# A change to a kernel

A Trainium2 kernel in raw Bass. Each change is traced through the code before it is run; then its result is given, and at the end why.

## The inputs

From the reference program:

~~~python
D_MODEL = 2048
BATCH = 1
SEQ = 256
DEPTH = 2
HEAD_DIM = 128
ATTN_WIDTH = D_MODEL // 2
N_HEADS_A = ATTN_WIDTH // HEAD_DIM
IDX_HEADS = 16
IDX_DIM = 64
INDEX_TOPK = 256
Q_BLOCK = 128
REL_BUCKETS = 32
REL_MAX_DIST = 128
CONV_CH = D_MODEL // 2
CONV_WIDTH = 31
POOL_WINDOWS = (2, 4, 8, 16)
POOL_GROUPS = len(POOL_WINDOWS)
POOL_CH = D_MODEL // POOL_GROUPS
N_GROUPS = 4
EXPERTS_PER_GROUP = 4
N_EXPERTS = N_GROUPS * EXPERTS_PER_GROUP
EXPERT_FF = D_MODEL // 4
INNER_TOPK = 2
IN_SPLITS = (ATTN_WIDTH, HEAD_DIM, HEAD_DIM, IDX_HEADS * IDX_DIM, IDX_DIM, IDX_HEADS, 2 * CONV_CH)
IN_WIDTH = sum(IN_SPLITS)
MIX_WIDTH = ATTN_WIDTH + CONV_CH
N_EVEN = (DEPTH + 1) // 2
N_ODD = DEPTH // 2
NORM_EPS = 1e-6
kernel_name = "dsa_conformer_pool_hmoe_hybrid"
_drawn_inputs = setup_inputs
def setup_inputs(seed: int = 0) -> dict:
    key = jax.random.key(seed)
    ks = jax.random.split(key, 24)
    def nrm(k, shape, scale):
        return jax.random.normal(k, shape, jnp.float32) * scale
    def gain(k, shape):
        return 1.0 + 0.05 * jax.random.normal(k, shape, jnp.float32)
    return {
        "x": nrm(ks[0], (BATCH, SEQ, D_MODEL), 1.0),
        "rel_bias": nrm(ks[1], (REL_BUCKETS, N_HEADS_A), 0.5),
        "mix_norm_e": gain(ks[2], (N_EVEN, D_MODEL)),
        "w_in_e": nrm(ks[3], (N_EVEN, D_MODEL, IN_WIDTH), D_MODEL ** -0.5),
        "q_norm_e": gain(ks[4], (N_EVEN, HEAD_DIM)),
        "k_norm_e": gain(ks[5], (N_EVEN, HEAD_DIM)),
        "conv_w_e": nrm(ks[6], (N_EVEN, CONV_WIDTH, CONV_CH), CONV_WIDTH ** -0.5),
        "conv_b_e": nrm(ks[7], (N_EVEN, CONV_CH), 0.02),
        "conv_ln_g_e": gain(ks[8], (N_EVEN, CONV_CH)),
        "conv_ln_b_e": nrm(ks[9], (N_EVEN, CONV_CH), 0.02),
        "w_out_e": nrm(ks[10], (N_EVEN, MIX_WIDTH, D_MODEL), MIX_WIDTH ** -0.5),
        "mix_norm_o": gain(ks[11], (N_ODD, D_MODEL)),
        "pool_w_o": nrm(ks[12], (N_ODD, POOL_GROUPS, POOL_CH, POOL_CH), POOL_CH ** -0.5),
        "pool_scale_o": gain(ks[13], (N_ODD, D_MODEL)),
        "ffn_norm": gain(ks[14], (DEPTH, D_MODEL)),
        "router_group_w": nrm(ks[15], (DEPTH, D_MODEL, N_GROUPS), D_MODEL ** -0.5),
        "router_group_b": nrm(ks[16], (DEPTH, N_GROUPS), 0.01),
        "router_expert_w": nrm(ks[17], (DEPTH, D_MODEL, N_EXPERTS), D_MODEL ** -0.5),
        "router_expert_b": nrm(ks[18], (DEPTH, N_EXPERTS), 0.01),
        "w_gate": nrm(ks[19], (DEPTH, N_EXPERTS, D_MODEL, EXPERT_FF), D_MODEL ** -0.5),
        "w_up": nrm(ks[20], (DEPTH, N_EXPERTS, D_MODEL, EXPERT_FF), D_MODEL ** -0.5),
        "w_down": nrm(ks[21], (DEPTH, N_EXPERTS, EXPERT_FF, D_MODEL), EXPERT_FF ** -0.5),
    }
def setup_inputs(seed=0):
    import zlib
    import numpy as np
    out = dict(_drawn_inputs(seed))
    spreads = {}
    factors = {'q_norm_e': 2.822,
     'k_norm_e': 2.755,
     'conv_ln_b_e': 3.107,
     'router_group_b': 3.613,
     'router_expert_b': 4.706}
    for name, (base, spread) in spreads.items():
        noise = np.random.default_rng([zlib.crc32(name.encode()), seed]).standard_normal(out[name].shape)
        drawn = base * np.exp(spread * noise) if base else spread * noise
        out[name] = __import__('jax').numpy.asarray(drawn.astype(out[name].dtype))
    for name, factor in factors.items():
        out[name] = (out[name] * factor).astype(out[name].dtype)
    return out
~~~

## The kernel

This version passes the check below. Parts that the changes do not touch are left out, as marked.

~~~python
from contextlib import ExitStack
import numpy as np
import concourse.bass as bass
from concourse import mybir
ALU = mybir.AluOpType
ACT = mybir.ActivationFunctionType
F32 = mybir.dt.float32
I32 = mybir.dt.int32
F32R = mybir.dt.float32r
X = mybir.AxisListType.X
P = 128
D = 2048
SEQ = 256
NT = SEQ // P
KC = D // P
HEADS, HD = 8, 128
# ... lines 17 to 20 left out
CC = CCH // P
PAD = TAPS - 1
WINDOWS = (2, 4, 8, 16)
NG, EPG = 4, 4
# ... lines 25 to 33 left out
IK0 = 2304
GA0 = 2384
# ... lines 36 to 42 stand in the diff
ROUND = NG * EPG * 12
PASS_BLOCKS = EPG * 12
# ... lines 45 to 50 left out
V_CB, V_LG, V_LB, V_QN, V_KN = 0, CC, 2 * CC, 3 * CC, 3 * CC + 1
# ... lines 52 to 65 left out
JOBS = mixer0_jobs()
JOB_AT = {name: i for i, (name, _) in enumerate(JOBS)}
BANKS = dict(JOBS)
# ... lines 69 to 73 left out
def owner_before(name, bank):
    before = [n for n, banks in JOBS[:JOB_AT[name]] if bank in banks]
# ... lines 76 to 81 left out
def build(nc, a):
    x_in, out = a["x"], a["out"]
    ctx = ExitStack()
    with ctx:
        def sb(name, shape, dt=F32):
            return ctx.enter_context(nc.sbuf_tensor(name, shape, dt))
        def sem(name):
            return ctx.enter_context(nc.semaphore(name))
        x_sb = sb("x_sb", [P, NT, D])
        xn = sb("xn", [P, NT * D])
        split_hi = sb("split_hi", [P, SPLITS, HALF], F32R)
        split_lo = sb("split_lo", [P, SPLITS, HALF], F32R)
        cat = sb("cat", [P, 4 * D], F32R)
        ring = sb("ring", [P, RING, BLK])
# ... lines 96 to 108 stand in the diff
        before = const_sb[:, P:2 * P]
        slot_no = const_sb[:, 2 * P:3 * P]
# ... lines 111 to 117 stand in the diff
            assert at + n <= WORK, (at, n)
            flat = work[:, at:at + n]
            if len(shape) == 2:
                flat = flat.rearrange("p (a b) -> p a b", b=shape[1])
# ... lines 122 to 127 stand in the diff
        conv, o = cut(o, CC, SEQ)
        iqT, o = cut(o, CC, SEQ)
        ikT, o = cut(o, SEQ)
        kT, o = cut(o, SEQ)
        v_sb, o = cut(o, NT, P)
        k_sb, o = cut(o, NT, P)
# ... lines 134 to 140 stand in the diff
        ksq, o = cut(o, 8)
        hsq, o = cut(o, NT, HEADS)
        hms, o = cut(o, NT, HEADS)
        hrs, o = cut(o, NT, HEADS)
# ... lines 145 to 152 stand in the diff
        mean_sb = il_relu[:, 0, 0:SEQ]
        rvar = top8[:, 0, 0:NT]
# ... lines 155 to 163 stand in the diff
            return [cat[:, at + i * a * b:at + (i + 1) * a * b].rearrange("p (a b) -> p a b", b=b) for i in range(2)]
        hT = cat_cut(0, KC, SEQ)
        convT = cat_cut(0, CC, SEQ)
        attnT = cat_cut(2 * D, HEADS, SEQ)
        dT = cat_cut(0, KC, SEQ)
# ... lines 169 to 181 stand in the diff
        pick, o3 = cut(o3, NT, P)
        comb_now, o3 = cut(o3, NT, EPG)
        comb_slot, o3 = cut(o3, EPG)
        lgt, o3 = cut(o3, NT, 20)
# ... lines 186 to 200 left out
        assert o3 <= GAIN_AT
        vec_rows = conv.rearrange("p a b -> p (a b)")[:, 0:3 * P].rearrange("p (a b) -> p a b", a=3)
        one_hot = conv.rearrange("p a b -> p (a b)")[0:BUCKETS, 512:1024]
        rel_sb = conv.rearrange("p a b -> p (a b)")[0:BUCKETS, 1024:1024 + HEADS]
        bias_row = conv.rearrange("p a b -> p (a b)")[0:HEADS, 1536:2048]
        npass_i = sb("npass_i", [P, 4], I32)
        ps = ctx.enter_context(nc.psum_tensor("ps", [P, 8, 512], F32))
        bias_dram = nc.dram_tensor("bias_dram", [HEADS, 512], F32, kind="Internal").ap()
        DVE_CHUNKS = ((0, 1), (4, 5))
        POOL_CHUNKS, SHARED_CHUNKS = (3, 2), (6, 7)
# ... lines 211 to 220 stand in the diff
        x_stored = sem("x_stored")
        down_started = sem("down_started")
# ... lines 223 to 229 left out
        xn_done = sem("xn_done")
# ... lines 231 to 266 left out
        mixer_in = [sem(f"mixer_in{s}") for s in range(RING)]
# ... lines 268 to 276 left out
        gain_in = sem("gain_in")
# ... lines 278 to 284 left out
        for l in range(2):
            moe.append({n: sem(f"{n}_{l}") for n in (
# ... lines 287 to 290 left out
            moe[l]["in"] = [sem(f"moe_in{l}_{s}") for s in range(RING)]
# ... lines 292 to 296 left out
        def kvi_block(kq):
            def parts(slot):
                out = []
                for h in range(2):
                    rows = slice(4 * kq + 2 * h, 4 * kq + 2 * h + 2)
                    mid, end = h * HALF + 2 * KVW, h * HALF + 2 * (KVW + IKW)
# ... lines 303 to 327 left out
        def unit_done(eng, l, p, e, kind):
            eng.wait_ge(moe[l]["used"], p * (2 * PASS_BLOCKS) + (8 * (UNITS.index((e, kind)) + 1) + SPLITS))
        def moe_slot(l, j):
            return (MOE0[l] + j) % RING
        def wait_for_job(eng, name):
            if name in STREAM_END:
                eng.wait_ge(mixer_used, STREAM_END[name])
            else:
                eng.wait_ge(job_done, job_number(name))
# ... lines 337 to 339 left out
        def emptied(name):
# ... lines 341 to 343 left out
            return {"a": (u_done, i + 1), "g": (th_done, i + 1), "flip": (bias_out, 1), "kvi": (k_scaled, 2), "iq": (iq_out, i + 1),
                    "kT": (kT_out, 1), "il": (relu_done, i + 1), "q": (qn_done, 2 * i + 2), "qT": (qT_out, i + 1),
# ... lines 346 to 351 stand in the diff
            for t in range(NT):
                sp.dma_start(x_sb[:, t, :], x_in[0, t * P:(t + 1) * P, :]).then_inc(x_loaded[t], 16)
            sp.dma_start(gain, a["mix_norm_e"].partition_broadcast(P)).then_inc(gain_in, 16)
            def small_loads():
                for dst, name in ((rel_sb, "rel_bias"), (one_hot, "one_hot")):
                    sp.dma_start(dst, a[name]).then_inc(rows_in, 16)
                row = lambda name, n: a[name][0].rearrange("(c p) -> c p", p=P)
                for at, src, n in ((V_CB, row("conv_b_e", CC), CC), (V_LG, row("conv_ln_g_e", CC), CC),
                                   (V_LB, row("conv_ln_b_e", CC), CC), (V_QN, a["q_norm_e"], 1),
                                   (V_KN, a["k_norm_e"], 1)):
                    sp.dma_start(vec_rows[at:at + n, 0, :], src).then_inc(rows_in, 16)
# ... lines 363 to 377 stand in the diff
                    small_loads()
                if b >= RING:
                    sp.wait_ge(mixer_lo, 2 * (b - RING + 1))
                for dst, src in parts(s):
                    sp.dma_start(dst, src).then_inc(mixer_in[s], 16)
            def load_moe(l, g, j):
                sp.dma_start(ring[:, moe_slot(l, j):moe_slot(l, j) + 1, :], moe_source(l, g, j)) \
                    .then_inc(moe[l]["in"][moe_slot(l, j)], 16)
            def stream_round(l, base):
                split = moe[l]["lo"]
                with sp.Fori(0, NG - 1) as g:
                    for j in range(RING, PASS_BLOCKS):
                        sp.wait_ge(split, g * (2 * PASS_BLOCKS) + 2 * (base + j - RING + 1))
                        if UNITS[j // 4] == (0, "d") and j % 4 == 0:
                            sp.sem_inc(down_started, 1)
                        load_moe(l, g, j)
                    for j in range(RING):
                        sp.wait_ge(split, g * (2 * PASS_BLOCKS) + 2 * (base + PASS_BLOCKS + j - RING + 1))
                        load_moe(l, g + 1, j)
                for j in range(RING, PASS_BLOCKS):
                    sp.wait_ge(split, 2 * ((NG - 1) * PASS_BLOCKS + base + j - RING + 1))
                    load_moe(l, NG - 1, j)
            for l in range(2):
                for j in range(RING):
                    owner = MOE0[l] + j - RING
                    if l == 0:
                        sp.wait_ge(mixer_lo, 2 * (owner + 1))
                    elif owner < POOL0:
                        sp.wait_ge(moe[0]["lo"], splits_more + 2 * (owner - MOE0[0] + 1))
                    else:
                        sp.wait_ge(pool_lo, 2 * (owner - POOL0 + 1))
                    load_moe(l, 0, j)
                stream_round(l, 0)
                sp.wait_ge(moe[l]["route_done"], 1)
                more = sp.value_load(npass_i[0:1, 2 * l + 1:2 * l + 2], min_val=0, max_val=NG)
                with sp.If(more > 0):
                    for j in range(RING):
                        sp.wait_ge(moe[l]["lo"], 2 * (ROUND + j - RING + 1))
                        load_moe(l, 0, j)
                    stream_round(l, ROUND)
                if l == 0:
                    splits_more = more * (2 * PASS_BLOCKS)
                    for g in range(NG):
                        sp.wait_ge(moe[0]["lo"], splits_more + 2 * (ROUND - RING + g + 1))
# ... lines 422 to 424 left out
                else:
                    for i in range(8):
                        t, b = i // 4, i % 4
                        sp.wait_ge(moe[1]["x_moved"], more * 8 + (8 * (NG - 1) + i + 2))
                        cols = slice(b * 512, (b + 1) * 512)
                        sp.dma_start(out[0, t * P:(t + 1) * P, cols], x_sb[:, t, cols]).then_inc(x_stored, 16)
            sp.wait_ge(x_stored, 16 * 8)
        @block.gpsimd
        def _(pool):
            def root(i):
# ... lines 435 to 438 left out
                nc.gpsimd.tensor_tensor(rstd[:, i], meansq[:, i], minus_half[:, 0:NT], ALU.pow) \
                    .then_inc(rstd_done, 1)
            def head_root(n, dst, tmp, src, width):
                nc.gpsimd.tensor_scalar(tmp, src, 1.0 / HD, EPS, ALU.mult, ALU.add).then_inc(head_ms, 1)
                pool.wait_ge(head_ms, n + 1)
                nc.gpsimd.tensor_tensor(dst, tmp, minus_half[:, 0:width], ALU.pow).then_inc(head_rs, 1)
# ... lines 445 to 447 left out
            def step(ins):
                ins.then_inc(pool_step, 1)
# ... lines 450 to 456 stand in the diff
                for w in range(first, last):
                    if w + 1 < last:
                        if w > first:
                            pool.wait_ge(pool_step, steps[0])
# ... lines 461 to 467 stand in the diff
            pool.wait_ge(vec_out, 1)
            for i in range(2):
                convolve(POOL_CHUNKS[0], 16 * i, (16, TAPS)[i])
                for t in range(NT):
                    pool.wait_ge(hsq_done, NT * i + t + 1)
                    heads = slice(4 * i, 4 * i + 4)
                    head_root(1 + NT * i + t, hrs[:, t, heads], hms[:, t, heads], hsq[:, t, heads], 4)
            convolve(POOL_CHUNKS[1], 0, TAPS)
            for n in range(SHARED_TAPS):
# ... lines 477 to 480 left out
                before = conv[:, c, :] if w else vec_sb[:, V_CB + c:V_CB + c + 1].to_broadcast([P, SEQ])
                step(nc.gpsimd.tensor_tensor(conv[:, c, :], products[n % 4], before, ALU.add))
            pool.wait_ge(ln_step, 4)
            nc.gpsimd.tensor_tensor(rstd_conv, rvar, minus_half[:, 0:NT], ALU.pow).then_inc(ln_pool, 1)
            def add_passes(l):
# ... lines 486 to 488 left out
                with pool.Fori(1, n) as p:
                    for i in range(8):
                        t, b = i // 4, i % 4
                        pool.wait_ge(m["staged"], (p - 1) * 8 + (i + 1))
                        cols = x_sb[:, t, b * 512:(b + 1) * 512]
                        nc.gpsimd.tensor_tensor(cols, stage[:, i % STAGES, :], cols, ALU.add).then_inc(m["x_moved"], 1)
# ... lines 495 to 500 left out
        def _(act):
# ... lines 502 to 511 left out
            def load_gain(i, row):
                act.wait_ge(xn_done, NT * i)
                act.dma_start(gain, row.partition_broadcast(P)).then_inc(gain_in, 16)
# ... lines 515 to 518 left out
            def split_to(end):
                for u in range(at[0], end):
                    b, n = u // 2, 2 * (KVW + IKW) if u // 2 in kvi_at else HALF
                    if u % 2 == 0:
                        act.wait_ge(mixer_in[b % RING], mixer_landed(b))
                    if u >= SPLITS:
                        act.wait_ge(mixer_used, u - SPLITS + 1)
                    copy(split_hi[:, u % SPLITS, 0:n], raw_half(b % RING, u % 2, n)).then_inc(mixer_hi, 1)
                at[0] = end
            def split_past(name, more):
                split_to(STREAM_END[name] + more)
# ... lines 530 to 541 left out
            copy(bias_row, ps[0:HEADS, 3, :]).then_inc(vec_out, 1)
# ... lines 543 to 555 left out
            act.dma_start(bias_up, bass.AP(tensor=bias_dram.tensor, offset=0,
                                           ap=[[1, P], [512, HEADS], [1, SEQ]])).then_inc(bias_loaded, 16)
# ... lines 558 to 570 left out
            copy(bias_sb.rearrange("p h s -> p (h s)"), ps[:, 2:6, :].rearrange("p b n -> p (b n)")).then_inc(bias_out, 1)
            split_past("iq1", 1)
            iq_copy(1)
            for i in range(12):
# ... lines 575 to 578 left out
                nc.scalar.activation(il_relu[:, i % 2, :], ps[:, BANKS[f"il{i}"][0], :], ACT.Relu).then_inc(relu_done, 1)
# ... lines 580 to 594 left out
            for i in range(4):
# ... lines 596 to 598 left out
                wait_job(f"qT{i}")
# ... lines 600 to 615 left out
            for i in range(6):
# ... lines 617 to 619 left out
                dst = pT0[:, i * 512:(i + 1) * 512] if i < 2 else pT1[:, (i - 2) // 2, (i % 2) * 512:(i % 2) * 512 + 512]
                copy(dst, ps[:, BANKS[f"pT{i}"][0], :]).then_inc(pT_out, 1)
# ... lines 622 to 631 left out
            for n in range(SHARED_TAPS):
                c, w = SHARED_CHUNKS[n % 2], n // 2
                if n >= len(products):
                    act.wait_ge(pool_step, POOL_STEPS + n - len(products) + 1)
                copy(products[n % 4], uT[:, c, w:w + SEQ], cw_sb[:, w * CC + c:w * CC + c + 1]).then_inc(tap_made, 1)
# ... lines 637 to 639 left out
            for h in range(2):
                act.wait_ge(ln_step, 2 + h)
                half = slice(4 * h, 4 * h + 4)
                nc.scalar.activation(vsq[:, half, :], conv[:, half, :], ACT.Square).then_inc(squared, 1)
            split_past("wa3", 4)
            def hi_of_conv(j):
                act.wait_ge(conv_done, j + 1)
                copy(convT[0][:, 2 * j:2 * j + 2, :], conv[:, 2 * j:2 * j + 2, :]).then_inc(conv_hi, 1)
            for j in range(4):
                act.wait_ge(ln_step, 5 + j)
                for c in (2 * j, 2 * j + 1):
                    last = nc.scalar.activation(conv[:, c, :], conv[:, c, :], ACT.Identity,
# ... lines 652 to 654 left out
                nc.scalar.activation(th_conv[:, 2 * j:2 * j + 2, :], conv[:, 2 * j:2 * j + 2, :], ACT.Tanh) \
# ... lines 656 to 659 left out
            load_gain(1, a["ffn_norm"][0:1, :])
            split_to(STREAM_END["wc3"])
            def moe_act(l):
                m = moe[l]
                norm(1 if l == 0 else 3)
                for q in range(0, 8, 2):
                    t, kq = q // 4, q % 4
                    act.wait_ge(xT_done, 8 * (1 + l) + q + 1)
                    copy(hT32[:, 4 * kq:4 * kq + 4, t * P:(t + 1) * P], ps[:, q, :].rearrange("p (k s) -> p k s", k=4)) \
                        .then_inc(xT_out, 1)
                def split(p, first, last):
                    for u in range(first, last):
                        if u % 2 == 0:
                            act.wait_ge(m["in"][moe_slot(l, u // 2)],
                                        p * (16 * PASS_BLOCKS // RING) + 16 * (u // 2 // RING + 1))
# ... lines 675 to 679 left out
                act.wait_ge(m["exp_in"], 2)
                nc.scalar.activation(ex_e, el, ACT.Exp).then_inc(m["exp_out"], 1)
# ... lines 682 to 689 stand in the diff
                        .then_inc(m["slots_hi"], 1)
                for q in range(4):
# ... lines 692 to 695 left out
                def one_pass(p, first_pass=False):
# ... lines 697 to 706 left out
                    for u in range(4, 19):
                        split(p, u, u + 1)
                        if not first_pass and u - 3 in SCATTER_AT:
# ... lines 710 to 713 left out
                            if i >= STAGES:
                                act.wait_ge(m["x_moved"], (p - 1) * 8 + (i - STAGES + 2))
                            copy(stage[:, i % STAGES, :], ps[:, BANK_Y + i % 4, :]).then_inc(m["staged"], 1)
# ... lines 717 to 740 left out
                    one_pass(p)
                unit_done(act, l, more + (NG - 1), EPG - 1, "d")
# ... lines 743 to 754 stand in the diff
                    act.wait_ge(mix_done, 2 * (u // 2 - 1))
                copy(split_hi[:, u % SPLITS, :], raw_half((POOL0 + u // 2) % RING, u % 2)).then_inc(pool_hi, 1)
            moe_act(1)
        @block.vector
        def _(dve):
            tt = nc.vector.tensor_tensor
            ts = nc.vector.tensor_scalar
            stt = nc.vector.scalar_tensor_tensor
            nc.vector.memset(minus_half[:], -0.5)
# ... lines 764 to 768 left out
            def norm(i, permuted):
                if i:
                    dve.wait_ge(x_ready, i)
                else:
                    dve.wait_ge(x_loaded[0], 16)
                stt(out=xn[:, 0:D], in0=x_sb[:, 0, :], scalar=1.0, in1=x_sb[:, 0, :], op0=ALU.mult, op1=ALU.mult,
                    accum_out=sumsq[:, i, 0:1]).then_inc(sq_done, 1)
                dve.wait_ge(gain_in, 16 * (i + 1))
                dve.wait_ge(rstd_done, i + 1)
                dve.wait_ge(sq_done, NT * (i + 1))
# ... lines 779 to 785 stand in the diff
                    stt(out=dst, in0=src, scalar=rstd[:, i, t:t + 1], in1=by, op0=ALU.mult, op1=ALU.mult).then_inc(xn_done, 1)
            def low(dst, full, hi):
                return tt(dst, full, hi.bitcast(F32), ALU.subtract)
            def split_channels():
                for q in range(8):
                    t, kq = q // 4, q % 4
                    at = (slice(None), slice(4 * kq, 4 * kq + 4), slice(t * P, (t + 1) * P))
# ... lines 793 to 805 left out
            def convolve(first, last):
                for n in range(first, last):
# ... lines 808 to 812 left out
                    else:
                        dve.wait_ge(conv_step, n - 1)
                        stt(out=conv[:, c, :], in0=uT[:, c, w:w + SEQ], scalar=tap, in1=conv[:, c, :],
                            op0=ALU.mult, op1=ALU.add).then_inc(conv_step, 1)
# ... lines 817 to 828 left out
            def split_past(name, more, taps=0):
                split_to(STREAM_END[name] + more, taps)
            def gated_input(i):
# ... lines 832 to 834 left out
                stt(out=uT[:, 4 * i:4 * i + 4, PAD:PAD + SEQ], in0=th_glu, scalar=1.0,
                    in1=ps[:, first:first + 2, :].rearrange("p b (c s) -> p (b c) s", s=SEQ),
                    op0=ALU.add, op1=ALU.mult).then_inc(u_done, 1)
                dve.wait_ge(u_done, i + 1)
            def normalise_q(i):
                for t in range(NT):
                    dve.wait_ge(qsq_done, NT * i + t + 1)
                    nc.vector.tensor_reduce(hsq[:, t, 4 * i:4 * i + 4],
                                            qn[:, t, 512 * i:512 * i + 512].rearrange("p (h d) -> p h d", h=4),
                                            X, ALU.add).then_inc(hsq_done, 1)
# ... lines 845 to 853 left out
            for t in range(NT):
                ts(k_sb[:, t, :], ps[:, t, 0:P], ksq[:, 4 + t:5 + t], None, ALU.mult).then_inc(k_scaled, 1)
# ... lines 856 to 875 left out
            for r in range(TOPK // 8):
# ... lines 877 to 879 left out
                for t in range(NT):
                    S = (t + 1) * P
                    src = picked if r else score
                    if r:
                        dve.wait_ge(topk_step, n - 2)
                    nc.vector.max(top8[:, t, :], src[:, t, 0:S]).then_inc(topk_step, 1)
                    n += 1
                    dve.wait_ge(topk_step, n)
                    nc.vector.match_replace(picked[:, t, 0:S], top8[:, t, :], src[:, t, 0:S], TAKEN).then_inc(topk_step, 1)
# ... lines 889 to 895 left out
            for t in range(NT):
                S = (t + 1) * P
                stt(out=picked[:, t, 0:S], in0=picked[:, t, 0:S], scalar=NEG, in1=causal[:, SEQ - S:SEQ],
                    op0=ALU.add, op1=ALU.add).then_inc(topk_step, 1)
            split_past("q0", 1)
            dve.wait_ge(topk_step, n + 4)
            for t, (dst, src) in enumerate(((logits0, bias_sb[:, :, P:SEQ]), (bias_sb, bias_sb))):
                S = (t + 1) * P
                tt(dst, src, picked[:, t, 0:S].unsqueeze(1).to_broadcast([P, HEADS, S]), ALU.add).then_inc(logit_step, 1)
# ... lines 905 to 913 left out
            for t, (flat, lg) in enumerate(((flat0, logits0), (flat1, bias_sb))):
                wait_job(f"lg{t}")
                first, end = BANKS[f"lg{t}"][0], BANKS[f"lg{t}"][-1] + 1
                src = ps[:, first:end, :].rearrange("p b n -> p (b n)")
                stt(out=flat, in0=src, scalar=HD ** -0.5, in1=flat, op0=ALU.mult, op1=ALU.add).then_inc(logit_step, 1)
# ... lines 919 to 938 left out
            def add_x(n, t, bank):
                cols = x_sb[:, t, n * 512:(n + 1) * 512]
                tt(cols, ps[:, bank, :], cols, ALU.add).then_inc(x_added, 1)
# ... lines 942 to 945 left out
            for n in range(3):
                split_past(f"wa{n}", 2, 4)
                add_job(f"wa{n}")
            split_past("wa3", 0, 4)
            convolve(at[1], DVE_TAPS)
            wait_job("mean")
            ts(mean_sb, ps[:, BANKS["mean"][0], 0:SEQ], 1.0 / CCH, None, ALU.mult).then_inc(ln_step, 1)
            dve.wait_ge(ln_step, 1)
# ... lines 954 to 967 stand in the diff
                two = conv[:, 2 * j:2 * j + 2, :]
                tt(two, two, ps[:, BANKS["rstd"][0], 0:SEQ].unsqueeze(1).to_broadcast([P, 2, SEQ]), ALU.mult).then_inc(ln_step, 1)
            def silu(j):
                dve.wait_ge(th_conv_done, j + 1)
                two = conv[:, 2 * j:2 * j + 2, :]
                stt(out=two, in0=th_conv[:, 2 * j:2 * j + 2, :], scalar=1.0, in1=two, op0=ALU.add, op1=ALU.mult) \
                    .then_inc(conv_done, 1)
            def lo_of_conv(j):
                dve.wait_ge(conv_hi, j + 1)
                two = slice(2 * j, 2 * j + 2)
                low(convT[1][:, two, :], conv[:, two, :], convT[0][:, two, :]).then_inc(conv_lo, 1)
# ... lines 979 to 990 left out
            for n in range(4):
                split_past(f"wc{n}", min(2, 4 * (3 - n)))
                if n == 0:
                    dve.wait_ge(x_added, 8)
# ... lines 995 to 1001 stand in the diff
                turned_channels(1 + l)
                def split(p, first, last):
                    for u in range(first, last):
                        dve.wait_ge(m["hi"], p * (2 * PASS_BLOCKS) + (u + 1))
                        low(split_lo[:, u % SPLITS, :], raw_half(moe_slot(l, u // 2), u % 2), split_hi[:, u % SPLITS, :]) \
# ... lines 1007 to 1009 left out
                def chain(ins):
                    steps[0] += 1
                    ins.then_inc(m["route_step"], 1)
                    dve.wait_ge(m["route_step"], steps[0])
                def first_max(dst, src, val):
                    chain(nc.vector.tensor_reduce(val, src, X, ALU.max))
                    chain(tt(t4a, src, val.to_broadcast([P, NT, 4]), ALU.is_equal))
                    chain(tt(t4a, t4a, prio.unsqueeze(1).to_broadcast([P, NT, 4]), ALU.mult))
                    chain(nc.vector.tensor_reduce(gmax, t4a, X, ALU.max))
# ... lines 1019 to 1026 stand in the diff
                tick_off().then_inc(m["exp_in"], 1)
                dve.wait_ge(m["exp_out"], 1)
                chain(nc.vector.tensor_reduce(col(1), ex_g, X, ALU.add))
                chain(nc.vector.reciprocal(col(2), col(1)))
# ... lines 1031 to 1033 left out
                chain(tt(p4, lgt[:, :, NG:20].rearrange("p t (g e) -> p t g e", g=NG),
                         oneh.unsqueeze(3).to_broadcast([P, NT, NG, EPG]), ALU.mult))
                chain(nc.vector.tensor_reduce(el, prod.rearrange("p t (g e) -> p t e g", g=NG), X, ALU.add))
                first_max(sel1, el, col(3))
                chain(stt(out=t4b, in0=sel1, scalar=NEG, in1=el, op0=ALU.mult, op1=ALU.add))
# ... lines 1039 to 1077 left out
                def y_lo(p, b):
                    dve.wait_ge(m["y_hi"], p * 4 + (b + 1))
                    cols = slice(b * 512, (b + 1) * 512)
                    low(y[1][:, cols], ps[:, BANK_Y + b, :], y[0][:, cols]).then_inc(m["y_lo"], 1)
                def add_y(p, i):
                    t, b = i // 4, i % 4
                    dve.wait_ge(m["scattered"], p * 8 + (i + 1))
                    cols = x_sb[:, t, b * 512:(b + 1) * 512]
                    tt(cols, ps[:, BANK_Y + b, :], cols, ALU.add).then_inc(m["x_moved"], 1)
# ... lines 1087 to 1089 left out
                def one_pass(p, first_pass=False):
                    def gate(e):
                        dve.wait_ge(m["th_gate_done"], p * EPG + (e + 1))
                        stt(out=gated[:, e % 2, :], in0=th_gate[:, e % 2, :], scalar=1.0, in1=ps[:, e % 2, :],
                            op0=ALU.add, op1=ALU.mult).then_inc(m["gated_done"], 1)
# ... lines 1095 to 1145 left out
                    add_y(more + (NG - 1), i)
                dve.wait_ge(m["x_moved"], n * 8 + 1)
# ... lines 1148 to 1154 stand in the diff
                    .then_inc(pool_lo, 1)
            for u in range(SPLITS):
# ... lines 1157 to 1161 left out
            for i in range(8):
# ... lines 1163 to 1168 left out
                tt(mixed[:, i % 2, :], ps[:, i, :], scale_bc[:, g * 512:(g + 1) * 512], ALU.mult).then_inc(mix_step, 1)
                dve.wait_ge(mix_step, 2 * i + 1)
                cols = x_sb[:, t, g * 512:(g + 1) * 512]
                tt(cols, mixed[:, i % 2, :], cols, ALU.add).then_inc(mix_step, 1)
# ... lines 1173 to 1176 left out
        def _(pe):
            mm = nc.tensor.matmul
# ... lines 1179 to 1182 left out
            def turn_vectors():
# ... lines 1184 to 1188 left out
                mm(ps[0:HEADS, 3, :], rel_sb, one_hot, start=True, stop=True).then_inc(vec_done, 1)
            def turn_x(i, n):
                for q in range(8):
                    t, kq = q // 4, q % 4
                    if kq == 0:
                        pe.wait_ge(xn_done, NT * i + t + 1)
# ... lines 1195 to 1219 left out
            def channels_job(name, between=lambda q: None):
                start_job(name)
                for q in range(8):
                    between(q)
                    w = next_unit(2, 512)
                    for k in range(2):
                        first, end = q == 0 and k == 0, q == 7 and k == 1
# ... lines 1227 to 1241 left out
            def kvi_job():
                start_job("kvi")
                for q in range(8):
# ... lines 1245 to 1248 left out
                    for k in range(2):
                        first, end = q == 0 and k == 0, q == 7 and k == 1
# ... lines 1251 to 1387 left out
            out_job("wa3", attnT, beside_wa3)
            pe.wait_ge(conv_step, DVE_TAPS)
            pe.wait_ge(pool_step, POOL_STEPS + SHARED_TAPS)
            channel_sum("mean", conv, 1)
# ... lines 1392 to 1396 left out
            for t in range(NT):
                last = mm(ps[:, BANKS["rstd"][0], t * P:(t + 1) * P], ones[:], rstd_diag[:, t, :], start=True, stop=True)
            last.then_inc(job_done, 1)
# ... lines 1400 to 1413 stand in the diff
                mm(ps[:, BANK_T, 0:NG], before, oneh[:, 0, :], start=True, stop=True)
                mm(ps[:, BANK_T, 8:8 + NG], ones[:], oneh[:, 0, :], start=True, stop=False)
                mm(ps[:, BANK_T, 8:8 + NG], before, oneh[:, 1, :], start=False, stop=True)
                mm(ps[:, BANK_T, 16:16 + NG], ones[:], oneh[:, 0, :], start=True, stop=False)
                mm(ps[:, BANK_T, 16:16 + NG], ones[:], oneh[:, 1, :], start=False, stop=True).then_inc(m["rank_done"], 1)
                def gather(p, quads=range(4)):
                    pe.wait_ge(m["pick_ready"], p + 1)
                    for q in quads:
                        if q >= 2:
                            pe.wait_ge(m["gather_out"], p * 4 + (q - 1))
                        for k in range(4 * q, 4 * q + 4):
                            for t in range(NT):
                                last = mm(ps[:, GATHER_BANK[q], (k % 4) * P:(k % 4 + 1) * P],
# ... lines 1427 to 1502 left out
                    one_pass(p)
                for i in range(8):
# ... lines 1505 to 1511 stand in the diff
                   start=True, stop=False)
                last = mm(ps[:, bank, off + P:off + SEQ], xn[:, D + c * P:D + (c + 1) * P],
                          band[:, 1, g * SEQ + P:(g + 1) * SEQ], start=False, stop=True)
# ... lines 1515 to 1528 left out
def shape_constants():
    i = np.arange(P)
    before = (i[:, None] < i[None, :]).astype(np.float32)
# ... lines 1532 to 1543 left out
    band = np.zeros((SEQ, NG, SEQ), np.float32)
# ... lines 1545 to 1547 left out
    band = band.reshape(NT, P, NG * SEQ).transpose(1, 0, 2)
# ... lines 1549 to 1561 left out
~~~

## The check

Each version is built for the chip and then run in the instruction-level simulator with its race detector on. The run must end, and the outputs must be finite and agree with the reference within bounds. A version can fail by a data race, a semaphore race, a deadlock, NaN or inf, wrong values, a read of memory that it has not written, or a refusal by the build. The simulator fills memory that was never written with NaN and refuses most reads of bytes that still belong to an earlier tile.

## Change 1, to the kernel above

~~~diff
--- before.py
+++ after.py
@@ -36,7 +36,7 @@
 GG0 = 3408
 KVW = 256
 IKW = 80
-RING = 6
+RING = 8
 BLK = 4 * 512
 HALF = BLK // 2
 SPLITS = 4
@@ -96,13 +96,13 @@
         const_sb = sb("const_sb", [P, 4 * P + SEQ + 8])
         vec_sb = sb("vec_sb", [P, V_ROWS])
         cw_sb = sb("cw_sb", [P, CW_ROWS])
-        router_w = sb("router_w", [P, 2, KC, 20])
-        router_b = sb("router_b", [P, 2, 20])
+        router_w = sb("router_w", [P, KC, 20])
+        router_b = sb("router_b", [P, 20])
         ones = sb("ones", [P, P])
         sumsq = sb("sumsq", [P, 4, NT])
         meansq = sb("meansq", [P, 4, NT])
         rstd = sb("rstd", [P, 4, NT])
-        minus_half = sb("minus_half", [P, SEQ])
+        minus_half = sb("minus_half", [P, 8])
         tick = sb("tick", [P, 24])
         upside = const_sb[:, 3 * P + SEQ + 8:]
         ident = const_sb[:, 0:P]
@@ -111,7 +111,7 @@
         causal = const_sb[:, 3 * P:3 * P + SEQ]
         prio = const_sb[:, 3 * P + SEQ:3 * P + SEQ + 4]
         pickT = sb("pickT", [P, NT, P], F32R)
-        WORK = 13448
+        WORK = 9968
         work = sb("work", [P, WORK])
         def cut(at, *shape):
             n = int(np.prod(shape))
@@ -122,6 +122,7 @@
             if len(shape) == 3:
                 flat = flat.rearrange("p (a b c) -> p a b c", b=shape[1], c=shape[2])
             return flat, at + n
+        STAGES = 3
         GAIN_AT = CC * (PAD + SEQ) + CC * SEQ
         gain, _ = cut(GAIN_AT, D)
         uT, o = cut(0, CC, PAD + SEQ)
@@ -134,7 +135,8 @@
         ik2, o = cut(o, NT, P)
         iw_sb, o = cut(o, NT, IH)
         il_relu, o = cut(o, 2, 512)
-        tap_out, o = cut(o, 2, SEQ)
+        tap_out = k_sb.rearrange("p t d -> p (t d)").rearrange("p (i s) -> p i s", s=SEQ)
+        tap_out2 = ik2.rearrange("p t d -> p (t d)")
         score, o = cut(o, NT, SEQ)
         picked, o = cut(o, NT, SEQ)
         top8, o = cut(o, NT, 8)
@@ -145,8 +147,8 @@
         smax, o = cut(o, NT, HEADS)
         ssum, o = cut(o, NT, HEADS)
         srec, o = cut(o, NT, HEADS)
-        bias_sb, o = cut(o, HEADS, SEQ)
-        logits0, o = cut(o, HEADS, P)
+        bias_sb = xn[:, NT * HEADS * HD:].rearrange("p (h s) -> p h s", h=HEADS)
+        logits0 = il_relu.rearrange("p a b -> p (a b)").rearrange("p (h s) -> p h s", h=HEADS)
         bias_up = uT.rearrange("p a b -> p (a b)")[:, 0:HEADS * SEQ].rearrange("p (h s) -> p h s", h=HEADS)
         th_glu = logits0.rearrange("p h s -> p (h s)").rearrange("p (c s) -> p c s", s=SEQ)
         th_conv = uT.rearrange("p a b -> p (a b)")[:, 0:CC * SEQ].rearrange("p (h s) -> p h s", h=CC)
@@ -155,9 +157,9 @@
         rstd_conv = top8[:, 0, NT:2 * NT]
         rstd_diag = il_relu[:, 1, 0:SEQ].rearrange("p (t s) -> p t s", t=NT)
         vsq = iqT
-        products = [tap_out[:, 0, :], tap_out[:, 1, :], il_relu[:, 0, SEQ:], il_relu[:, 1, SEQ:]]
+        products = [tap_out[:, 0, :], tap_out2, il_relu[:, 0, SEQ:], il_relu[:, 1, SEQ:]]
         qn = xn[:, 0:NT * HEADS * HD].rearrange("p (t c) -> p t c", t=NT)
-        qT = xn[:, NT * HEADS * HD:].rearrange("p (h s) -> p h s", h=HEADS)
+        qT = iqT
         pT0 = qn.rearrange("p t c -> p (t c)")[:, 0:HEADS * P]
         pT1 = iqT.rearrange("p a b -> p (a b)").rearrange("p (s c) -> p s c", s=2)
         def cat_cut(at, a, b):
@@ -169,13 +171,12 @@
         hgT = cat_cut(0, KC, P)
         actT = cat_cut(2 * D, FC, P)
         y = [cat[:, (2 + i) * D:(3 + i) * D] for i in range(2)]
-        scale_bc, o2 = cut(8020, D)
-        band, o2 = cut(o2, NT, 4 * SEQ)
+        scale_bc = gain
+        next_gain, o2 = cut(0, D)
         mixed, o2 = cut(o2, 2, 512)
-        hT32, _ = cut(8020, KC, SEQ)
-        STAGES = 3
+        band, _ = cut(GAIN_AT + D + STAGES * 512, NT, 4 * SEQ)
+        hT32, _ = cut(0, KC, SEQ)
         stage, end = cut(GAIN_AT + D, STAGES, 512)
-        assert end <= 8020
         th_gate, o3 = cut(0, 2, 512)
         gated, o3 = cut(o3, 2, 512)
         act, o3 = cut(o3, 512)
@@ -211,10 +212,11 @@
         DVE_TAPS = 4 * TAPS
         POOL_STEPS = 2 * TAPS * len(POOL_CHUNKS)
         SHARED_TAPS = TAPS * len(SHARED_CHUNKS)
-        const_in = sem("const_in")
+        router_in = sem("router_in")
         rows_in = sem("rows_in")
         x_loaded = [sem(f"x_loaded{t}") for t in range(NT)]
         scale_in = sem("scale_in")
+        band_in = sem("band_in")
         bias_stored = sem("bias_stored")
         bias_loaded = sem("bias_loaded")
         bias_out = sem("bias_out")
@@ -346,6 +348,12 @@
                     "lg": (logit_step, 3 + 3 * i), "mean": (ln_step, 1), "var": (ln_step, 4), "rstd": (ln_step, 8),
                     "wa": (x_added, 2 * i + 2), "wc": (x_added, 2 * i + 10), "pT": (pT_out, i + 1),
                     "oT": (attn_lo, i + 1)}[kind]
+        def load_router(eng, l):
+            for cols, name in ((slice(0, NG), "group"), (slice(NG, 20), "expert")):
+                eng.dma_start(router_w[:, :, cols], a[f"router_{name}_w"][l].rearrange("(p k) g -> p k g", k=KC)) \
+                    .then_inc(router_in, 16)
+                eng.dma_start(router_b[:, cols], a[f"router_{name}_b"][l:l + 1, :].partition_broadcast(P)) \
+                    .then_inc(router_in, 16)
         block = ctx.enter_context(nc.Block())
         @block.sync
         def _(sp):
@@ -363,15 +371,7 @@
                 taps = a["conv_w_e"][0].rearrange("w (c p) -> (w c) p", p=P)
                 for h in range(2):
                     sp.dma_start(vec_rows[0:CW_HALF, 1 + h, :], taps[h * CW_HALF:(h + 1) * CW_HALF, :]).then_inc(rows_in, 16)
-                for l in range(2):
-                    sp.dma_start(router_w[:, l, :, 0:NG], a["router_group_w"][l].rearrange("(p k) g -> p k g", k=KC)) \
-                        .then_inc(const_in, 16)
-                    sp.dma_start(router_w[:, l, :, NG:20], a["router_expert_w"][l].rearrange("(p k) g -> p k g", k=KC)) \
-                        .then_inc(const_in, 16)
-                    sp.dma_start(router_b[:, l, 0:NG], a["router_group_b"][l:l + 1, :].partition_broadcast(P)) \
-                        .then_inc(const_in, 16)
-                    sp.dma_start(router_b[:, l, NG:20], a["router_expert_b"][l:l + 1, :].partition_broadcast(P)) \
-                        .then_inc(const_in, 16)
+                load_router(sp, 0)
             for b, parts in enumerate(mixer_blocks):
                 s = b % RING
                 if b == RING:
@@ -450,7 +450,7 @@
                 steps[0] += 1
             def convolve(c, first, last):
                 times = lambda w: step(nc.gpsimd.tensor_tensor(
-                    tap_out[:, w % 2, :], uT[:, c, w:w + SEQ],
+                    (tap_out[:, 0, :], tap_out2)[w % 2], uT[:, c, w:w + SEQ],
                     cw_sb[:, w * CC + c:w * CC + c + 1].to_broadcast([P, SEQ]), ALU.mult))
                 pool.wait_ge(u_done, c // 4 + 1)
                 times(first)
@@ -461,7 +461,7 @@
                         times(w + 1)
                     pool.wait_ge(pool_step, steps[0] - (w + 1 < last))
                     before = conv[:, c, :] if w else vec_sb[:, V_CB + c:V_CB + c + 1].to_broadcast([P, SEQ])
-                    step(nc.gpsimd.tensor_tensor(conv[:, c, :], tap_out[:, w % 2, :], before, ALU.add))
+                    step(nc.gpsimd.tensor_tensor(conv[:, c, :], (tap_out[:, 0, :], tap_out2)[w % 2], before, ALU.add))
                 pool.wait_ge(pool_step, steps[0])
             pool.wait_ge(kvi_out, 2)
             head_root(0, ksq[:, 4:6], ksq[:, 2:4], ksq[:, 0:2], 2)
@@ -682,8 +682,8 @@
                 act.wait_ge(m["route_done"], 1)
                 if l == 0:
                     load_gain(2, a["mix_norm_o"])
-                    act.dma_start(scale_bc, a["pool_scale_o"][0:1, :].partition_broadcast(P)).then_inc(scale_in, 16)
-                    act.dma_start(band, a["band"]).then_inc(scale_in, 16)
+                    act.dma_start(band, a["band"]).then_inc(band_in, 16)
+                    load_router(act, 1)
                 def slots_hi(p, q):
                     act.wait_ge(m["gathered"], p * 4 + (q + 1))
                     copy(hgT[0][:, 4 * q:4 * q + 4, :], ps[:, GATHER_BANK[q], :].rearrange("p (k s) -> p k s", k=4)) \
@@ -743,12 +743,14 @@
                 y_hi()
             moe_act(0)
             norm(2)
+            act.dma_start(next_gain, a["ffn_norm"][1:2, :].partition_broadcast(P)).then_inc(gain_in, 16)
+            act.wait_ge(xn_done, NT * 3)
+            act.dma_start(scale_bc, a["pool_scale_o"][0:1, :].partition_broadcast(P)).then_inc(scale_in, 16)
             for u in range(2 * NG):
                 if u == SPLITS:
                     for i in range(8):
                         act.wait_ge(dT_done, i + 1)
                         copy(dT[0][:, 2 * i:2 * i + 2, :], ps[:, i, :].rearrange("p (c s) -> p c s", c=2)).then_inc(pooled_hi, 1)
-                    load_gain(3, a["ffn_norm"][1:2, :])
                 if u % 2 == 0:
                     act.wait_ge(pool_in[u // 2], 16)
                 if u >= SPLITS:
@@ -779,7 +781,7 @@
                 if i == 0:
                     dve.wait_ge(x_loaded[1], 16)
                 for t in range(NT):
-                    dst, src, by = xn[:, t * D:(t + 1) * D], x_sb[:, t, :], gain
+                    dst, src, by = xn[:, t * D:(t + 1) * D], x_sb[:, t, :], next_gain if i == 3 else gain
                     if permuted:
                         dst = dst.rearrange("p (k j) -> p k j", k=KC)
                         src, by = [z.rearrange("p (j k) -> p k j", k=KC) for z in (src, by)]
@@ -954,14 +956,13 @@
             for h in range(2):
                 half = conv[:, 4 * h:4 * h + 4, :]
                 tt(half, half, mean_sb.unsqueeze(1).to_broadcast([P, 4, SEQ]), ALU.subtract).then_inc(ln_step, 1)
-            split_past("wa3", 3)
+            split_past("wa3", 4)
             wait_job("var")
             ts(rvar, ps[:, BANKS["var"][0], 0:NT], 1.0 / CCH, EPS, ALU.mult, ALU.add).then_inc(ln_step, 1)
             dve.wait_ge(ln_pool, 1)
             for t in range(NT):
                 ts(rstd_diag[:, t, :], ident, rstd_conv[:, t:t + 1], None, ALU.mult).then_inc(diag_done, 1)
             add_job("wa3")
-            split_past("wa3", 4)
             def scale_conv(j):
                 if j == 0:
                     wait_job("rstd")
@@ -995,7 +996,6 @@
                 add_job(f"wc{n}")
             dve.wait_ge(x_added, 16)
             tick_off().then_inc(x_ready, 1)
-            dve.wait_ge(const_in, 16 * 8)
             def moe_dve(l):
                 m = moe[l]
                 norm(1 if l == 0 else 3, True)
@@ -1019,8 +1019,9 @@
                     chain(tt(dst, t4a, gmax.to_broadcast([P, NT, 4]), ALU.is_equal))
                 col = lambda i: stat[:, i, :].unsqueeze(2)
                 dve.wait_ge(m["router_done"], 1)
+                dve.wait_ge(router_in, 16 * 4 * (l + 1))
                 src = ps[:, 2, 0:64].rearrange("p (t c) -> p t c", t=NT)[:, :, 0:20]
-                chain(tt(lgt, src, router_b[:, l, :].unsqueeze(1).to_broadcast([P, NT, 20]), ALU.add))
+                chain(tt(lgt, src, router_b[:].unsqueeze(1).to_broadcast([P, NT, 20]), ALU.add))
                 glog = lgt[:, :, 0:NG]
                 chain(nc.vector.tensor_reduce(col(0), glog, X, ALU.max))
                 chain(tt(oneh, glog, col(0).to_broadcast([P, NT, NG]), ALU.subtract))
@@ -1148,7 +1149,7 @@
                 tick_off().then_inc(x_ready, 1)
             moe_dve(0)
             norm(2, False)
-            dve.wait_ge(scale_in, 32)
+            dve.wait_ge(scale_in, 16)
             def pool_split(u):
                 dve.wait_ge(pool_hi, u + 1)
                 low(split_lo[:, u % SPLITS, :], raw_half((POOL0 + u // 2) % RING, u % 2), split_hi[:, u % SPLITS, :]) \
@@ -1400,14 +1401,14 @@
             out_job("wc0", convT, lambda q: pe.wait_ge(conv_lo, q + 1))
             for n in range(1, 4):
                 out_job(f"wc{n}", convT)
-            pe.wait_ge(const_in, 16 * 8)
             def moe_pe(l):
                 m = moe[l]
                 pe.sem_inc(m["used"], SPLITS)
                 turn_x(1 if l == 0 else 3, 1 + l)
+                pe.wait_ge(router_in, 16 * 4 * (l + 1))
                 for t in range(NT):
                     for k in range(KC):
-                        last = mm(ps[:, 2, 32 * t:32 * t + 20], hT32[:, k, t * P:(t + 1) * P], router_w[:, l, k, :],
+                        last = mm(ps[:, 2, 32 * t:32 * t + 20], hT32[:, k, t * P:(t + 1) * P], router_w[:, k, :],
                                   start=(k == 0), stop=(k == KC - 1))
                 last.then_inc(m["router_done"], 1)
                 pe.wait_ge(m["rank_in"], 1)
@@ -1505,7 +1506,7 @@
                     scatter(more + (NG - 1), i, True)
             moe_pe(0)
             pe.wait_ge(xn_done, NT * 3)
-            pe.wait_ge(scale_in, 32)
+            pe.wait_ge(band_in, 16)
             for c in range(KC):
                 bank, off, g = c // 2, (c % 2) * SEQ, c // 4
                 mm(ps[:, bank, off:off + SEQ], xn[:, c * P:(c + 1) * P], band[:, 0, g * SEQ:(g + 1) * SEQ],
~~~

### Trace

1. The hunks in order.
- `RING` 6→8 (slots, `mixer_in`, `moe_in`).
- `router_w` and `router_b` hold one layer; `minus_half` is 8 wide.
- `WORK` 13448→9968.
- `tap_out` aliases `k_sb`, `tap_out2` aliases `ik2`.
- `bias_sb` goes to the upper half of `xn`, `logits0` to `il_relu`.
- `products[1]` and `qT` (now `iqT`) move.
- `scale_bc = gain`; `next_gain` is at 0, `band` after `stage`, `hT32` at 0.
- `const_in` becomes `router_in`; `band_in` is added.
- `load_router` is called on SP for layer 0 and on ACT for layer 1.
- The Pool `convolve` uses the new buffers.
- ACT loads `band`, then `next_gain`, then `scale_bc`; `load_gain(3, ...)` goes.
- `norm(3)` on DVE reads `next_gain`.
- `split_past("wa3", 4)` moves earlier; the router waits move and the scale waits change.

2. Space. `ring` grows by 2*2048 = 4096 words. Freed: 340 (router), 248 (`minus_half`), 3480 (`work`), together 4068. Net growth is 28 words, 112 bytes. The printed tensors come to roughly 52,800 words, about 211,000 bytes, against the about 208 KiB that the Trainium skill's SBUF page gives as usable. `V_ROWS`, `CW_ROWS` and some declarations are left out, so an exact sum cannot be formed, but 112 bytes of growth shows no overflow.

3. Offsets in `work`. `uT` is 0..2288, `conv` 2288..4336, `gain` and `iqT` 4336..6384, `stage` 6384..7920, `band` 7920..9968. The last ends exactly at `WORK`. `next_gain` is 0..2048, `mixed` 2048..3072, `hT32` 0..4096. All slices are in bounds. `minus_half` is read at widths 2 and 4, within 8.

4. Ring of 8. Mixer block 8 waits `mixer_lo` >= 2, block 9 waits 4: the previous owner's two halves. In the MoE, 48/8 = 6 loads per slot per group give 96, matching `16 * PASS_BLOCKS // RING`. At j=8, `range(RING, PASS_BLOCKS)` still includes the earliest `UNITS` boundary from which `down_started` could be posted. For layer 1, j=0..3 have owner MOE0[0]+188+j and wait on the layer 0 counts; j=4..7 wait on `pool_lo` 2..8. These counts close.

5. Router reload. PE waits `router_in` >= 64 before its layer 0 matmuls, DVE waits 64 before its add. ACT issues the second four DMAs only after `route_done` >= 1, behind both readers. Layer 1 waits 128. No increment of the second set can meet the first wait.

6. `split_past("wa3", 4)` before `wait_job("var")`. ACT reaches its own split to +4 after squares that wait `ln_step` 2 and 3, which DVE has posted by then. The four extra units need `mixer_used` up to the end of wa3, and PE finishes wa3 before it finishes "mean". No cycle appears.

7. Mixer aliases. `qT` in `iqT`: are the pT copies into `pT1` early? Copies i=2..5 hold the second block's softmax, which needs lg1, the last reader of `qT`. `bias_sb` sits in `xn` 2048..4095, while `qn` uses 0..2047. The order of the kT jobs against the first `u_done`, and of `th_glu` against il, is in left-out lines.

8. `scale_bc` over `gain`. ACT waits `xn_done` >= 6 before loading it, so norm 2 has read `gain`. DVE waits `scale_in` 16 before multiplying. PE waits `band_in` 16. `band` reuses words of `il_relu`, `score` and the like only after `route_done`. This closes.

9. `next_gain` load. It is issued right after ACT's `norm(2)`. Its region held layer 0 expert buffers, finished before `x_ready` for norm 2. Its semaphore is `gain_in`. DVE's norm 2 waits `gain_in` >= 48, meant for the initial load, `load_gain(1)` and `load_gain(2)`. The removed `load_gain(3)` waited `xn_done` >= 6, so its increments came behind that wait. The new DMA has no printed wait of that kind. Two DMAs, the third and fourth, can be in flight on one semaphore, and the DMA page of the Trainium skill says completion is not FIFO per issuing engine and partial counts can then mix. ACT's own `norm` body is left out, so the strength of this rests partly on unseen lines. In time, the third load is issued a whole expert phase earlier.

10. `hT32` over `next_gain`. At norm 3 DVE runs two instructions, t=0 then t=1, each `in1=by` with `by` all 2048 words of `next_gain`, each incrementing `xn_done` (to 7, then 8). PE in `turn_x(3, 2)` waits at q=0 only for `NT * i + t + 1` = 7. It transposes q=0 into bank 0 and raises `xT_done` to 17. ACT waits `xT_done` >= 8*2+0+1 = 17 and then copies to `hT32[:, 0:4, 0:128]`: words 0..127, 256..383, 512..639, 768..895 of `work`.

11. Is anything holding that copy until `xn_done` is 8? The printed ACT lines are `norm(3)`, then the loop with only the `xT_done` wait. ACT's earlier wait is `xn_done` >= 6. The t=1 read on DVE covers words 0..2047 with stride 16 for the permuted form, and over 2048 elements it lasts about 2.3 µs at one element per cycle. Four transposes and one copy start fit within that time. At q=2, words 1024..2047 in part are overwritten likewise. DVE's own copies for odd q are in its program order behind the norm; ACT's are not.

12. Did this exist before? Then `hT32` lay at 8020..12116 and `gain` at 4336..6384, disjoint. At layer 0 `gain` still lies at 4336 and `hT32` ends at 4096, so norm 1 is safe. Only layer 1 has the overlap. The values could also change, since the gain of token tile 1 would be replaced by activations, but the unordered access itself is met first.

13. Forecast. Space, ring counts, router reload and `band` look sound. The firmest fault is ACT writing `hT32` while DVE still reads `next_gain` for t=1, with only `xn_done` 7 between them. The shared `gain_in` count at norm 2 is a second, earlier but less certain candidate for a semaphore race. A data race is the most likely report.

Verdict before the run: it fails with a data race (chance of passing: 7 in 100).

### Result

The version failed with a semaphore race.

~~~text
SemaphoreRace: DVE (I-6429) waits for semaphore $172 gain_in >= 48, which can be met by Activation (I-3019) (incremented it to 48) and also by Activation (I-3857) (incremented it to 64): on hardware the wait may pass after either.
~~~

## Trying a fix

Step 9 found it: I-6429 is norm 2's `gain_in` wait for 48, I-3019 `load_gain(2)`, I-3857 the `next_gain` load. The latter must follow `xn_done` 6, behind that wait. Step 10's overlap is also mended: PE must see both norm 3 reads finished before `turn_x`.

~~~diff
--- before.py
+++ after.py
@@ -744,6 +744,6 @@
             moe_act(0)
             norm(2)
+            act.wait_ge(xn_done, NT * 3)
             act.dma_start(next_gain, a["ffn_norm"][1:2, :].partition_broadcast(P)).then_inc(gain_in, 16)
-            act.wait_ge(xn_done, NT * 3)
             act.dma_start(scale_bc, a["pool_scale_o"][0:1, :].partition_broadcast(P)).then_inc(scale_in, 16)
             for u in range(2 * NG):
@@ -1405,4 +1405,5 @@
                 m = moe[l]
                 pe.sem_inc(m["used"], SPLITS)
+                pe.wait_ge(xn_done, NT * (2 + 2 * l))
                 turn_x(1 if l == 0 else 3, 1 + l)
                 pe.wait_ge(router_in, 16 * 4 * (l + 1))
~~~

DVE raises `xn_done` to 6 only after its wait for 48, so the fourth increment now follows that wait; norm 3 still gets 64. PE's waits for 4 and 8 depend on DVE's norm alone, so no cycle appears, and every `xT_done` count behind them releases `hT32` copies after the gain is read. No space changes. The remaining risk is a mixer alias resting on left-out lines, or another hidden fault. Chance of passing: 77 in 100.

The patched version passed the check.

The run confirms that both added orders hold together without a deadlock, though not on a chip; the PE hunk was not tested alone. The load no longer overlaps norm 2. "PE must see" is too strong, since waits ahead of the `hT32` copies would do. "Must follow `xn_done` 6" is too strict for the reported race, since a wait on ACT for `gain_in` 48 before the `next_gain` DMA would put its increment after those that norm 2's wait counts. At layer 0 the PE wait is extra order, as `gain` and `hT32` are disjoint there. "DVE's norm alone" is false: norm also waits `rstd_done`, which Pool raises.

## Why change 1 failed

An increment that a `>=` wait does not count is safe when it is ordered after that wait, or after the increments that the wait counted; time elapsed is neither. In the starting kernel `load_gain(3, ...)` supplied the first order by its own `xn_done` wait.

The chip is exposed too: by the DMA page of the Trainium skill, two DMAs in flight on one semaphore can mix partial counts, so the wait may pass before `gain` has landed.

The trace in hindsight. Step 9 found the exact pair and count, then discounted it because ACT's `norm` body is left out and because the third load came a whole expert phase earlier. The printed `act.wait_ge(xn_done, NT * 3)` stands one line after the DMA, so it does not order the DMA's increment. Step 13 then ranked a later race above a fault it called earlier.

Step 11 also miscounts. The q=2 copy has kq=2 and writes `hT32[:, 8:12]`, from word 2048 on, outside `next_gain`. Words 1024 to 1151, 1280 to 1407, 1536 to 1663 and 1792 to 1919 belong to q=1, which step 11's own split of the copies gives to DVE; the lines of DVE's copies are left out. The q=0 overlap in step 10 stands in the printed waits, but no run reported it. The patched version closes it on PE, ahead of the transposes, so that the copies of ACT and DVE alike follow both reads; step 11 relied on program order for those of DVE.

To carry over. When an increment of a shared counting semaphore moves earlier, check for each `>=` wait for a lower count that the increment is ordered after that wait, or after the increments which that wait counts. If only elapsed time separates them, treat it as a semaphore race.
